# A change to a kernel

A Trainium2 kernel in raw Bass. Each change is traced through the code before it is run; then its result is given, and at the end why.

## The inputs

From the reference program:

~~~python
D_MODEL = 1024
BATCH = 1
SEQ = 512
DEPTH = 4
CHUNK = 64
N_META = 16
N_MIXERS = 4
EPS = 1e-6
NEG_INF = -1e30
ROPE_BASE = 10000.0
Q_BLOCK = 128
MLA_HEADS = 8
MLA_NOPE = 128
MLA_ROPE = 64
MLA_V = 128
MLA_QK = MLA_NOPE + MLA_ROPE
MLA_Q_LORA = 384
MLA_KV_LORA = 256
HGRN_EXPAND = 128
HGRN_HEADS = D_MODEL // HGRN_EXPAND
HGRN_DK = HGRN_EXPAND
HGRN_DV = D_MODEL // HGRN_HEADS
HGRN_CHUNK = 16
S5_GROUP = 16
S5_GROUPS = D_MODEL // S5_GROUP
S5_STATE = 64
S5_DT_MIN = 1e-3
S5_DT_MAX = 1e-1
RET_HEADS = 4
RET_DK = D_MODEL // RET_HEADS
RET_DV = 2 * RET_DK
FFN_HIDDEN = 2816
CONV_WIDTH = 3
N_MLA_L = (DEPTH + 3) // 4
N_HGRN_L = (DEPTH + 2) // 4
N_S5_L = (DEPTH + 1) // 4
N_RET_L = DEPTH // 4
kernel_name = "chunk_causal_hybrid_trunk"
F32 = jnp.float32
~~~

The reference program's inputs, by name, type and shape:

~~~text
x: float32 [1, 512, 1024]
meta_tokens: float32 [16, 1024]
norm_mix_g: float32 [4, 1024]
norm_ffn_g: float32 [4, 1024]
mla_w_down: float32 [1, 1024, 704]
mla_cq_norm_g: float32 [1, 384]
mla_ckv_norm_g: float32 [1, 256]
mla_w_uq: float32 [1, 384, 1536]
mla_w_ukv: float32 [1, 256, 2048]
mla_q_head_g: float32 [1, 192]
mla_k_head_g: float32 [1, 192]
mla_w_o: float32 [1, 1024, 1024]
hgrn_w_in: float32 [1, 1024, 4096]
hgrn_lb_logits: float32 [4, 1024]
hgrn_o_norm_g: float32 [1, 128]
hgrn_w_o: float32 [1, 1024, 1024]
s5_lam_re: float32 [1, 64, 64]
s5_lam_im: float32 [1, 64, 64]
s5_log_dt: float32 [1, 64]
s5_b_re: float32 [1, 64, 64, 16]
s5_b_im: float32 [1, 64, 64, 16]
s5_c_re: float32 [1, 64, 16, 64]
s5_c_im: float32 [1, 64, 16, 64]
s5_d: float32 [1, 1024]
s5_w_glu: float32 [1, 1024, 2048]
ret_w_in: float32 [1, 1024, 6144]
ret_gn_g: float32 [1, 2048]
ret_w_o: float32 [1, 2048, 1024]
ffn_w_up: float32 [4, 1024, 5632]
ffn_conv_w: float32 [4, 3, 5632]
ffn_conv_b: float32 [4, 5632]
ffn_w_down: float32 [4, 2816, 1024]
~~~

## The kernel

This version passes the check below. Parts that the changes do not touch are left out, as marked.

~~~python
from contextlib import ExitStack
import concourse.bass as bass
from concourse import mybir
F32 = mybir.dt.float32
F32R = mybir.dt.float32r
ALU = mybir.AluOpType
ACT = mybir.ActivationFunctionType
AX = mybir.AxisListType
P = 128
D = 1024
DT = D // P
SEQ, META = 512, 16
# ... lines 13 to 19 left out
AHEAD = 3
# ... lines 21 to 26 left out
HEADS = 8
NOPE, ROPE, VDIM = 128, 64, 128
QK = NOPE + ROPE
QL, KVL = 384, 256
FFN = 2816
KT = FFN // P
DOWN = (8, 7, 7)
RH, RDK, RDV = 4, 256, 512
# ... lines 35 to 43 left out
class Order:
    def __init__(self, sem, names, start=0):
        self.sem, self.names, self.start = sem, list(names), start
        self.index = {n: k for k, n in enumerate(self.names)}
        assert len(self.index) == len(self.names)
        self.at = 0
    def one(self, name):
        assert self.names[self.at] == name, (self.names[self.at], name)
        self.at = (self.at + 1) % len(self.names)
        return 1
    def step(self, name):
        self.one(name)
        return self.sem
    def done(self, name, round_=0):
        return round_ * len(self.names) + (self.start + self.index[name] + 1)
# ... lines 59 to 68 left out
def trunk(nc, a, stages):
# ... lines 70 to 74 left out
    with ctx:
        def sem(name):
            return ctx.enter_context(nc.semaphore(name))
# ... lines 78 to 91 left out
        hid = sb("hid", [P, KT, 2, T], F32R)
# ... lines 93 to 114 left out
        lo_ready = sem("lo_ready")
# ... lines 116 to 125 left out
        tail_hi = Order(sem("tail_hi"), ["hi"])
        tail_square = Order(sem("tail_square"), ["square"])
        tail_low = Order(sem("tail_low"), ["lo"])
        up_dve = Order(sem("up_dve"), [n for j in range(2) for n in
                                       [(n, j, s) for s in range(2) for n in ("tap0", "tap1", "conv")] + [("hidden", j)]])
        up_act = Order(sem("up_act"), [(n, j) for j in range(2) for n in ("silu", "hi")])
        up_pool = Order(sem("up_pool"), [("lo", j) for j in range(2)], start=1)
# ... lines 133 to 140 left out
        def load_unit(sp, u0, i=0, per=0):
            if u0 >= RING or per:
                sp.wait_ge(lo_ready, u0 + i * per - RING + 1)
            sp.dma_start(raw[:, u0 % RING, :], a["stream"][bass.ds(u0 + i * per, 1)].rearrange("a p n -> p (a n)"))\
              .then_inc(raw_landed[u0 % RING], 16)
        def round_unit(act, u0, i=0, per=0):
# ... lines 147 to 153 left out
        def split_unit(pool, u0, i=0, per=0):
            if u0 >= n_units and not per:
                return
            s = u0 % RING
            pool.wait_ge(hi_ready, u0 + i * per + 1)
            pool.tensor_tensor(wr[:, s, 1].rearrange("p a b -> p (a b)"), raw[:, s, :],
                               wr[:, s, 0].rearrange("p a b -> p (a b)").bitcast(F32), ALU.subtract).then_inc(lo_ready, 1)
# ... lines 161 to 197 left out
            def one(name, ins, wait=True):
                ins.then_inc(o.sem, o.one((pre, name)))
                if wait:
                    dve.wait_ge(o.sem, o.done((pre, name), r))
# ... lines 202 to 229 left out
        def first_tiles_pe(pe, n, u0, g):
            for t in range(first_tiles(n)):
                pe.wait_ge(lo_ready, u0 + t + 1)
                pe.wait_ge(tile_free, g + t - 2)
                project(pe, tile(g + 1 + t), (u0 + t) % RING, 0, split_tiles(xs, range(DT)), True, True, unit_done,
                        before={k: (tail_low.sem, tail_low.done("lo", 8 * n + k)) for k in range(DT) if t == 0})
# ... lines 236 to 258 left out
        def tail_hi_(act, n, m, made, value, i=0):
            act.wait_ge(made, value)
            if n in unsplit:
                act.sem_inc(tail_hi.sem, tail_hi.one("hi"))
                return
            act.activation(xs[:, m + 4 * i, 0], h[:, m + 4 * i], ACT.Copy, scale=gain_of(n, m, i))\
               .then_inc(tail_hi.sem, tail_hi.one("hi"))
# ... lines 266 to 270 left out
        def tail_low_(eng, n, m, i=0):
            eng.wait_ge(tail_hi.sem, tail_hi.done("hi", 8 * n + m + 4 * i))
            if n in unsplit:
                eng.sem_inc(tail_low.sem, tail_low.one("lo"))
                return
            eng.scalar_tensor_tensor(xs[:, m + 4 * i, 1], h[:, m + 4 * i], gain_of(n, m, i), xs[:, m + 4 * i, 0].bitcast(F32),
                                     ALU.mult, ALU.subtract).then_inc(tail_low.sem, tail_low.one("lo"))
        def last_stage_over(eng, n):
            eng.wait_ge(tail_sum.sem, tail_sum.done("summed", 8 * n + 7))
            eng.wait_ge(tail_low.sem, tail_low.done("lo", 8 * n + 7))
        def out_pe(pe, u0, g0, x):
            for m in range(DT):
                pe.wait_ge(lo_ready, u0 + m + 1)
# ... lines 284 to 304 left out
        def ffn_pe(pe, n, layer, u0, g0, last):
            x = split_tiles(xs, range(DT))
            ug, gg = u0, g0 + 1
            def up(s, i):
                pe.wait_ge(lo_ready, ug + s + 1 + i * 4)
# ... lines 310 to 319 left out
            pe.wait_ge(up_pool.sem, up_pool.done(("lo", 1), end - 1))
            late = {KT - 2 + j: (up_pool.sem, up_pool.done(("lo", j), end)) for j in range(2)}
            with pe.Fori(0, DT // 4) as i:
                for m in range(4):
                    pe.wait_ge(tile_free, gg + m - 3 + i * 4)
                    k0 = 0
                    for j, nb in enumerate(DOWN):
                        u = ug + 3 * m + j
                        pe.wait_ge(lo_ready, u + 1 + i * 12)
# ... lines 329 to 334 left out
        def ffn_dve(dve, n, layer, u0, g0, last):
# ... lines 336 to 340 left out
            with dve.Fori(0, KT // 2) as i:
                for j in range(2):
# ... lines 343 to 359 left out
                    dve.wait_ge(up_pool.sem, up_pool.done(("lo", j), R + i) - 1)
# ... lines 361 to 366 left out
            dve.wait_ge(up_pool.sem, up_pool.done(("lo", 1), R + KT // 2 - 1))
# ... lines 368 to 382 left out
        def ffn_act(act, n, layer, u0, g0, last):
            R = layer * (KT // 2)
            act.preload_act_table_set("silu_and_others")
            with act.Fori(0, KT // 2) as i:
                for s in range(4):
# ... lines 388 to 392 left out
                    else:
                        act.wait_ge(up_dve.sem, up_dve.done(("hidden", j), R + i))
                        act.activation(hid[:, bass.ds(i * 2 + j, 1), 0], scr[:, 3], ACT.Copy)\
                           .then_inc(up_act.sem, up_act.one(("hi", j)))
# ... lines 397 to 418 left out
        def ffn_pool(pool, n, layer, u0, g0, last):
            R = layer * (KT // 2)
            with pool.Fori(0, KT // 2) as i:
                for s in range(4):
                    split_unit(pool, u0 + AHEAD + s, i, 4)
                    j = s // 2
                    if s % 2 == 1:
                        pool.wait_ge(up_act.sem, up_act.done(("hi", j), R + i))
                        lo = hid[:, bass.ds(i * 2 + j, 1), 1].rearrange("p a b -> p (a b)")
                        hi = hid[:, bass.ds(i * 2 + j, 1), 0].rearrange("p a b -> p (a b)")
                        pool.tensor_tensor(lo, scr[:, 3], hi.bitcast(F32), ALU.subtract)\
                            .then_inc(up_pool.sem, up_pool.one(("lo", j)))
# ... lines 431 to 440 left out
        def mla(n, u0, g0):
# ... lines 442 to 507 left out
            uO = uH + HEADS
# ... lines 509 to 519 left out
            l_act = Order(sem("mla_l_act"), [("square", 3), ("square", 4), ("square", 0), ("kv", "ln"), ("kv", "exp"),
                                             ("square", 1), ("square", 2), ("hi", 3), ("hi", 4), ("square", 5),
                                             ("q", "ln"), ("q", "exp"), ("hi", 0), ("hi", 1), ("hi", 2)])
# ... lines 523 to 532 left out
            a_act = Order(sem("mla_a_act"), ["exp0", "seen", "exp1", "exp2", "copy0", "exp3", "copy1", "hi0", "copy2", "hi1", "hi2", "copy3"])
# ... lines 534 to 538 left out
            m_act = Order(sem("mla_m_act"), ["exp", "copy", "hi"])
            m_dve = Order(sem("mla_m_dve"), ["max", "less", "total", "inverse", "prob", "lo"])
# ... lines 541 to 544 left out
            def over(s, h):
                return {"V": lambda: (v_act, h + 1), "kn": lambda: (p_act.sem, p_act.done("kn", h)),
                        "qn": lambda: (p_act.sem, p_act.done("qn", h)), "qr": lambda: (p_dve.sem, p_dve.done("rot", h)),
                        "SUM": lambda: (p_dve.sem, p_dve.done("x", h)), "SPK": lambda: (p_scaled.sem, p_scaled.done("kr", h)),
                        "SPQ": lambda: (p_scaled.sem, p_scaled.done("qr", h)), "S0": lambda: (a_act.sem, a_act.done("seen", h)),
                        "S1": lambda: (a_act.sem, a_act.done("exp1", h)), "S2": lambda: (a_act.sem, a_act.done("exp2", h)),
                        "S3": lambda: (a_act.sem, a_act.done("exp3", h)), "T0": lambda: (a_act.sem, a_act.done("copy0", h)),
                        "T1": lambda: (a_act.sem, a_act.done("copy1", h)), "T2": lambda: (a_act.sem, a_act.done("copy2", h)),
                        "T3": lambda: (a_act.sem, a_act.done("copy3", h)), "O0": lambda: (a_dve.sem, a_dve.done("lo0", h)),
                        "O1": lambda: (a_dve.sem, a_dve.done("lo1", h)), "O2": lambda: (a_dve.sem, a_dve.done("lo2", h)),
                        "O3": lambda: (a_dve3.sem, a_dve3.done("lo3", h)), "TM": lambda: (m_act.sem, m_act.done("copy")),
                        "OM": lambda: (m_dve.sem, m_dve.done("lo"))}[s]()
            def pe_(pe):
# ... lines 558 to 568 left out
                def values(b):
                    g = gV + b
                    if b < 4:
                        pe.wait_ge(tile_free, g - 3)
                    else:
                        pe.wait_ge(v_act, 1)
                    R, q0 = (P if b < QB else META), first(b)
                    for k in range(2):
                        if b == 0:
                            pe.wait_ge(lo_ready, uV + k + 1)
                            pe.wait_ge(l_dve.sem, l_dve.done(("lo", 3 + k)))
                        for p, (w, v) in enumerate(((0, 0), (1, 0), (0, 1))):
                            for half in range(2):
                                mm = pe.matmul(ps[0:R, g % 4, half], split[3 + k][v][:, q0:q0 + R],
                                               wr[:, (uV + k) % RING, w, 4 * half:4 * half + 4].rearrange("p a b -> p (a b)"),
                                               start=k == 0 and p == 0, stop=k == 1 and p == 2)
                        if b == QB and k == 0:
                            mm.then_inc(unit_done, 1)
                    mm.then_inc(v_pe if b < QB else unit_done, 1)
                cq, ckv = [split[t] for t in range(3)], [split[t] for t in (3, 4)]
                lows = {k: (l_dve.sem, l_dve.done(("lo", k))) for k in range(3)}
                def key_(h):
                    free("kn", h)
                    pe.wait_ge(lo_ready, uH + h + 1)
# ... lines 593 to 619 left out
                def scores(b, h):
                    j, K, q0 = h % 2, keys(b), first(b)
                    free(f"S{b}", h)
                    f = line(f"S{b}", h)
# ... lines 624 to 634 left out
                    mm.then_inc(a_pe.sem, a_pe.one(f"S{b}"))
# ... lines 636 to 642 left out
                def output(b, h):
                    free(f"O{b}", h)
                    f = line(f"O{b}", h)
                    pe.wait_ge(a_act.sem, a_act.done(f"copy{b}", h))
# ... lines 647 to 650 left out
                    pe.matmul(f[:, 0:P], vt[0:META, QB, d], pt[b % 2][0:META, (b + 1) * P:(b + 2) * P], start=False, stop=True)\
                      .then_inc(o.sem, o.one(f"O{b}"))
# ... lines 653 to 666 left out
                def out_part(m, h, ks):
                    if ks[0] == 0:
                        free(f"out{m}", h)
                        pe.wait_ge(lo_ready, uO + m + 1)
                    for k in ks:
                        for p, (w, v) in enumerate(((0, 0), (0, 1), (1, 0))):
                            for q in range(2):
                                mm = pe.matmul(pair(f"out{m}", h)[:, q], wr[:, (uO + m) % RING, w, k], hid[:, k, v, q * HALF:(q + 1) * HALF],
# ... lines 675 to 700 left out
                def last_cycle(h):
# ... lines 702 to 715 left out
                    pe.wait_ge(m_dve.sem, m_dve.done("lo"))
# ... lines 717 to 724 left out
                for t in range(first_tiles(n), 6):
                    pe.wait_ge(lo_ready, u0 + t + 1)
# ... lines 727 to 735 left out
                for b in range(2):
                    values(b)
                latent_spread("q", gL + 1)
                for b in range(2, 5):
                    values(b)
# ... lines 741 to 753 left out
                for m in range(2, DT):
                    pe.wait_ge(lo_ready, uO + m + 1)
                    pe.wait_ge(tile_free, gO + m - 3)
                    project(pe, tile(gO + m), (uO + m) % RING, 0, split_tiles(hid, range(HEADS)), True, True, unit_done)
# ... lines 758 to 766 left out
            def dve_(dve):
# ... lines 768 to 781 left out
                def norm(name, g):
# ... lines 783 to 787 left out
                    for t in range(a0, a1):
                        dve.wait_ge(l_act.sem, l_act.done(("hi", t)))
                        dve.tensor_tensor(split[t][1], lat[t], split[t][0].bitcast(F32), ALU.subtract)\
                           .then_inc(l_dve.sem, l_dve.one(("lo", t)))
# ... lines 792 to 803 left out
                dve.sem_inc(tile_free, 1)
# ... lines 805 to 817 left out
                dve.sem_inc(tile_free, 1)
                dve.wait_ge(l_dve.sem, l_dve.done(("lo", 2)))
# ... lines 820 to 842 left out
                def look(b, h):
                    dve.wait_ge(a_pe.sem, a_pe.done(f"S{b}", h))
                    dve.reduce_max(stat[:, 8 * b:8 * b + 1], line(f"S{b}", h)[:, 0:keys(b)], AX.X, negate=True)\
                       .then_inc(a_dve.sem, a_dve.one(f"max{b}"))
                def share(b, h):
                    K = keys(b)
                    dve.wait_ge(a_act.sem, a_act.done(f"exp{b}", h))
# ... lines 850 to 853 left out
                def low(b, h):
                    q0 = first(b)
                    hi_, o = (a_act3, a_dve3) if b == 3 else (a_act, a_dve)
                    dve.wait_ge(hi_.sem, hi_.done(f"hi{b}", h))
                    dve.tensor_tensor(hid[:, h, 1, q0:q0 + P], line(f"O{b}", h)[:, 0:P], hid[:, h, 0, q0:q0 + P].bitcast(F32),
                                      ALU.subtract).then_inc(o.sem, o.one(f"lo{b}"))
                def meta_softmax(h):
                    three = seen.rearrange("p (a b) -> p a b", b=META)
                    each = lambda v: v.rearrange("p (a b) -> p a b", b=1).broadcast_to([META, HEADS, META])
                    dve.wait_ge(a_act.sem, a_act.done("seen", h))
# ... lines 864 to 875 left out
                def meta_low(h):
                    three = lambda v: v.rearrange("p (a b) -> p a b", b=META)
                    dve.wait_ge(m_act.sem, m_act.done("hi"))
                    dve.tensor_tensor(hid[:, 0:HEADS, 1, 0:META], three(line("OM", h)[:, 0:HEADS * META]),
                                      hid[:, 0:HEADS, 0, 0:META].bitcast(F32), ALU.subtract).then_inc(m_dve.sem, m_dve.one("lo"))
# ... lines 881 to 887 left out
                for h in range(HEADS):
# ... lines 889 to 896 left out
                    if h:
                        low(3, h - 1)
# ... lines 899 to 910 left out
                    low(0, h)
# ... lines 912 to 914 left out
                    low(1, h)
                    low(2, h)
# ... lines 917 to 920 left out
                low(3, HEADS - 1)
                dve.wait_ge(a_dve3.sem, a_dve3.done("lo3", HEADS - 1))
                dve.sem_inc(tile_free, gO - gV)
                out_dve(dve, n + 1, uO, gO)
            def act_(act):
# ... lines 926 to 928 left out
                def one(o, name, out, x, func, **kw):
                    act.activation(out, x, func, **kw).then_inc(o.sem, o.one(name))
# ... lines 931 to 938 left out
                def square(t):
                    round_unit(act, u0 + DOWN_ORDER.index(t) + AHEAD)
# ... lines 941 to 945 left out
                def high(t):
                    act.wait_ge(l_dve.sem, l_dve.done(("norm", t)))
                    one(l_act, ("hi", t), split[t][0], lat[t], ACT.Copy)
                def values(b):
                    if b < QB:
                        act.wait_ge(v_pe, b + 1)
                    else:
                        act.wait_ge(unit_done, uV + 2)
                    R = P if b < QB else META
                    act.activation(vt[0:R, b], flat(gV + b)[0:R], ACT.Copy).then_inc(v_act, 1)
# ... lines 956 to 958 left out
                round_unit(act, u0 + 3 + AHEAD)
# ... lines 960 to 967 left out
                values(0)
                values(1)
                for t in range(3):
                    high(t)
                for b in range(2, 5):
                    values(b)
                round_unit(act, uV + AHEAD)
                round_unit(act, uV + 1 + AHEAD)
# ... lines 976 to 993 left out
                def soft(b, h):
# ... lines 995 to 998 left out
                    one(a_act, f"exp{b}", prob[b][:, 0:K], line(f"S{b}", h)[:, 0:K], ACT.Exp, bias=stat[:, 8 * b:8 * b + 1],
                        accum_out=stat[:, 8 * b + 2:8 * b + 3])
                    if b == 0:
                        one(a_act, "seen", seen[:, h * META:(h + 1) * META], line("S0", h)[0:META, K:K + META], ACT.Copy)
                def copy(b, h):
                    act.wait_ge(a_pe.sem, a_pe.done(f"T{b}", h))
                    if b >= 2:
                        act.wait_ge(a_pe.sem, a_pe.done(f"O{b - 2}", h))
# ... lines 1007 to 1010 left out
                    one(a_act, f"copy{b}", pt[b % 2][:, 0:(b + 2) * P], line(f"T{b}", h)[:, 0:(b + 2) * P], ACT.Copy)
                def high_out(b, h):
                    q0 = first(b)
                    made, o = (a_pe3, a_act3) if b == 3 else (a_pe, a_act)
                    act.wait_ge(made.sem, made.done(f"O{b}", h))
                    one(o, f"hi{b}", hid[:, h, 0, q0:q0 + P], line(f"O{b}", h)[:, 0:P], ACT.Copy)
                for h in range(2):
                    round_unit(act, uH + h + AHEAD)
# ... lines 1019 to 1022 left out
                for h in range(HEADS):
# ... lines 1024 to 1036 left out
                    if more:
                        query(h + 2)
                        round_unit(act, uH + h + 2 + AHEAD)
# ... lines 1040 to 1048 left out
                    if last:
                        act.wait_ge(m_pe.sem, m_pe.done("OM"))
                        one(m_act, "hi", hid[:, 0:HEADS, 0, 0:META],
# ... lines 1052 to 1056 left out
                out_act(act, n + 1, uO, gO)
            def pool_(pool):
                for u in range(u0, uO):
                    split_unit(pool, u + AHEAD)
                out_pool(pool, n + 1, uO)
            return {"pe": pe_, "dve": dve_, "act": act_, "pool": pool_}
        def hgrn(n, u0, g0):
            C, NC = 16, T // 16
            names = ("q16", "kinv", "kt16", "q32", "k32", "q64", "k64", "q128", "k128", "vfm", "gate", "qraw", "sigq",
                     "fg", "kk", "G", "E", "Ei", "Et", "graw", "sigg", "o", "sqo", "ms", "fac", "masks")
# ... lines 1067 to 1079 left out
            A_SEQ = ["VK", "M", "OM", ("S", 0), ("S", 1), ("O", 0), ("S", 2), ("O", 1), ("S", 3), ("O", 2), ("O", 3),
                     "sq", "Q", "N", "F"]
            X_SEQ = ["VK", "M", "f'", "OM", ("S", 0), "e1'", "e2'", "q'", ("S", 1), ("O", 0), ("S", 2), ("O", 1), ("S", 3),
                     "ri'", ("O", 2), ("O", 3), "sq", "rg'", "e3'", "e4'", "Q", "i'", "g'", "N", "F", "e5'"]
            NO_TILE = ("e1", "e2", "e3", "e4", "e5", "ri", "rg", "sq", "Q", "F")
# ... lines 1085 to 1097 left out
            uO = u0 + 4 * HEADS
            UNIT_OF = {"f": 0, "q": 1, "i": 2, "g": 3}
            SPLIT = 3
            ROUNDED = {"ri": "i", "rg": "g"}
            def walk(eng, project_, attend):
                for s, _, g in prologue:
                    project_(s, 0, 0, g)
                with eng.Fori(0, HEADS - 1) as i:
                    for s, next_, g in body:
                        if next_:
                            project_(s, 1, i, g)
                        else:
                            attend(s, 0, i, g)
                for s, _, g in epilogue:
                    attend(s, HEADS - 1, 0, g)
# ... lines 1113 to 1118 left out
            p_dve = Order(sem("hgrn_p_dve"), ["forget", "k", "G", "tail", "q", "q16", "kinv", "kt16",
                                              "d16", "d32", "d64", "d128", "q32", "k32", "q64", "k64", "q128", "k128", "gate"])
            a_pe = Order(sem("hgrn_a_pe"), [s for s in A_SEQ if s not in ("sq", "F")])
            a_dve = Order(sem("hgrn_a_dve"),
# ... lines 1123 to 1129 stand in the diff
                def proj(s, r, i, g):
                    if s in NO_TILE or s in ("f", "q") and r == 0:
                        return
                    pe.wait_ge(lo_ready, u0 + 4 * r + UNIT_OF[s] + 1 + i * 4)
                    pe.wait_ge(tile_free, g - 3 + i * PER)
                    slot = (u0 + UNIT_OF[s]) % RING
                    if r and s == "i":
                        project(pe, tile(g), slot, 0, x[:SPLIT], True, False)
                        for b in range(2, QB):
                            output(b, 0, i, g_of(("O", b), g))
                        project(pe, tile(g), slot, SPLIT, x[SPLIT:], False, True, unit_done)
                        squares(i, g)
                    else:
                        project(pe, tile(g), slot, 0, x, True, True, unit_done)
                def squares(R, g):
                    pe.wait_ge(a_act.sem, a_act.done("sqo", R))
                    sums_pe(pe, g_of(("O", QB - 1), g), SUMS, [(b_["sqo"], P)]).then_inc(a_pe.sem, a_pe.one("Q"))
                def output(b, r, i, g):
# ... lines 1148 to 1151 left out
                    pe.wait_ge(tile_free, g_of(("S", b - 1) if b else "OM", g) + 1 + i * PER)
                    pe.matmul(f[:, 0:P], vt[:, b * P:(b + 1) * P], at_[b % 2], start=True, stop=False)
                    pe.matmul(f[:, 0:P], state[b], b_["q128"][:, c], start=False, stop=True)\
                      .then_inc(a_pe.sem, a_pe.one(("O", b)))
                def attend(s, r, i, g):
                    if s in ("sq", "F"):
# ... lines 1158 to 1162 left out
                    if s[0] == "O" and s != "OM":
# ... lines 1164 to 1190 left out
                    elif s[0] == "S":
# ... lines 1192 to 1194 left out
                            mm = pe.matmul(f[:, lv * P:(lv + 1) * P], b_[k_][:, c], b_[q_][:, c], start=True, stop=True)
                        if b < QB - 1:
                            pe.wait_ge(tile_free, g_of("VK", g) + 1 + i * PER)
                            mm = pe.matmul(f[:, 512:640], kt[:, b * P:(b + 1) * P], vt[:, b * P:(b + 1) * P],
# ... lines 1199 to 1205 stand in the diff
                return [x for t, next_, x in seq if t == s and not next_][0]
            def dve_(dve):
                dve.wait_ge(consts_in, 48)
                L4 = [lg[:, 8 * k:8 * k + 8] for k in range(4)]
# ... lines 1210 to 1216 left out
                for k in range(4):
                    small(f"sub{k}", L4[k], lm, ALU.subtract, L4[k])
# ... lines 1219 to 1234 left out
                def proj(s, r, i, g):
                    R = r + i
                    if s in UNIT_OF:
                        dst = {"f": "fg", "q": "qraw", "i": "vfm", "g": "graw"}[s]
                        dve.wait_ge(unit_done, u0 + 4 * r + UNIT_OF[s] + 1 + i * 4)
                        dve.tensor_tensor(halves(b_[dst]), tile(g), halves(rstd[:]), ALU.mult).then_inc(tile_free, 1)
                    elif s == "e1":
                        dve.wait_ge(p_act.sem, p_act.done("sigf", R))
                        dve.tensor_scalar(b_["fg"], b_["fg"], lb1[:, bass.ds(R, 1)], lb[:, bass.ds(R, 1)], ALU.mult, ALU.add)\
# ... lines 1244 to 1247 left out
                    elif s == "e2":
# ... lines 1249 to 1253 left out
                        tt(b_["Et"].rearrange("p (a b) -> p a b", b=C), Gv[:, :, C - 1:C].broadcast_to([P, NC, C]), Gv,
                           ALU.subtract, "tail")
# ... lines 1256 to 1259 left out
                        tt(b_["q16"], b_["qraw"], b_["E"], ALU.mult, "q16")
                        tt(b_["kinv"], b_["kk"], b_["Ei"], ALU.mult, "kinv")
                        tt(b_["kt16"], b_["kk"], b_["Et"], ALU.mult, "kt16")
                    elif s == "e5":
# ... lines 1264 to 1269 stand in the diff
                        dve.wait_ge(p_dve.sem, p_dve.done("d16", R))
                        pair = lambda d: d.rearrange("p (a b) -> p a b", b=2)
                        dd = [pair(d16[:, 1:33]), pair(d32), pair(d64)]
                        for name, src, dst in (("d32", dd[0], d32), ("d64", dd[1], d64), ("d128", dd[2], d128)):
                            tt(dst, src[:, :, 0], src[:, :, 1], ALU.mult, name)
                            dve.wait_ge(p_dve.sem, p_dve.done(name, R))
                        for lv, (w, src, dst) in enumerate(((16, ("q16", "kt16"), ("q32", "k32")),
                                                            (32, ("q32", "k32"), ("q64", "k64")),
                                                            (64, ("q64", "k64"), ("q128", "k128")))):
                            nb = SEQ // (2 * w)
                            if lv:
                                dve.wait_ge(p_act.sem, p_act.done(src[1], R))
                                dve.wait_ge(p_dve.sem, p_dve.done(src[1], R))
                            tt(v(dst[0], w)[:, :, 1], v(src[0], w)[:, :, 1], dd[lv][:, :, 0:1].broadcast_to([P, nb, w]),
# ... lines 1284 to 1290 stand in the diff
                        dve.wait_ge(a_act.sem, a_act.done("vt", R))
                        dve.tensor_copy(kt[:, 0:512], f[:, 512:1024]).then_inc(tile_free, 1)
                    elif s == "M":
                        dve.wait_ge(a_pe.sem, a_pe.done(s, R))
                        dve.tensor_copy(vt[0:META, 512:640], f[0:META, 0:P]).then_inc(a_dve.sem, a_dve.one("vtm"))
# ... lines 1296 to 1304 left out
                    elif s == "Q":
                        dve.wait_ge(a_pe.sem, a_pe.done(s, R))
                        gq = g_of(("O", QB - 1), g)
                        mean_rsqrt(dve, gq, [SUMS], P, root, b_["sqo"], a_dve, "f", R, free=gq + 1 + i * PER)
                    elif s == "N":
                        dve.wait_ge(a_pe.sem, a_pe.done(s, R))
                        dve.scalar_tensor_tensor(halves(b_["o"]), halves(b_["o"]), g_o, tile(g), ALU.mult, ALU.mult)\
# ... lines 1312 to 1318 stand in the diff
                        b = s[1]
                        dve.wait_ge(a_pe.sem, a_pe.done(s, R))
                        if b:
                            dve.wait_ge(a_dve.sem, a_dve.done(("at", b - 1), R))
                        masked = dve.tensor_tensor(mk, f[:, 0:512], b_["masks"][:, 0:512], ALU.mult)
                        if b < QB - 1:
                            masked.then_inc(a_dve.sem, a_dve.one(("mk", b)))
                            dve.wait_ge(tile_free, g_of(("S", b - 1) if b else "OM", g) + 1 + i * PER)
# ... lines 1327 to 1334 left out
                    else:
                        b = s[1]
                        c = slice(META + b * P, META + (b + 1) * P)
                        dve.wait_ge(a_pe.sem, a_pe.done(s, R))
                        out = dve.tensor_copy(b_["o"][:, c], f[:, 0:P])
                        if b < QB - 1:
# ... lines 1341 to 1346 stand in the diff
                last_stage_over(act, n)
                act.dma_start(b_["masks"][:, 0:512], a["hgrn_masks"]).then_inc(consts_in, 16)
                act.dma_start(scan_mask, a["hgrn_scan"]).then_inc(consts_in, 16)
                act.dma_start(misc[:, 336:372], a["hgrn_par"]).then_inc(consts_in, 16)
# ... lines 1351 to 1356 left out
                def proj(s, r, i, g):
                    R = r + i
                    unit = ROUNDED[s] if r and s in ROUNDED else None if r and s in ROUNDED.values() else s
                    if unit in UNIT_OF:
                        round_unit(act, u0 + 4 * r + UNIT_OF[unit] + AHEAD, i, 4)
                    if s in ("f", "q", "g"):
                        act.wait_ge(tile_free, g + 1 + i * PER)
                        src = {"f": "fg", "q": "qraw", "g": "graw"}[s]
                        dst = {"f": "fg", "q": "sigq", "g": "sigg"}[s]
                        f(b_[dst], b_[src], ACT.Sigmoid, "sig" + s)
                        if s == "f":
                            act.preload_act_table_set("natural_log_exp_and_others")
                    elif s == "e1":
                        act.wait_ge(p_dve.sem, p_dve.done("k", R))
                        f(b_["fg"], b_["fg"], ACT.Ln, "ln")
                    elif s == "e2":
                        act.wait_ge(p_dve.sem, p_dve.done("tail", R))
                        f(b_["E"], b_["G"], ACT.Exp, "E")
                        f(b_["Ei"], b_["G"], ACT.Exp, "Ei", scale=-1.0)
                        f(b_["Et"], b_["Et"], ACT.Exp, "Et")
                    elif s == "e4":
                        act.wait_ge(p_dve.sem, p_dve.done("kt16", R))
                        for w, src, dst in ((16, ("q16", "kt16"), ("q32", "k32")), (32, ("q32", "k32"), ("q64", "k64")),
                                            (64, ("q64", "k64"), ("q128", "k128"))):
                            if w > 16:
                                act.wait_ge(p_dve.sem, p_dve.done(src[1], R))
                                act.wait_ge(p_act.sem, p_act.done(src[1], R))
                            f(v(dst[0], w)[:, :, 0], v(src[0], w)[:, :, 0], ACT.Copy, dst[0])
                            f(v(dst[1], w)[:, :, 1], v(src[1], w)[:, :, 1], ACT.Copy, dst[1])
                        f(b_["k128"][:, 0:META], b_["kt16"][:, 0:META], ACT.Copy, "k128m")
                def attend(s, r, i, g):
                    R = r + i
                    if s == "VK":
                        act.wait_ge(a_pe.sem, a_pe.done(s, R))
                        f(vt[:, 0:512], flat(g)[:, 0:512], ACT.Copy, "vt", a_act)
                    elif s == "sq":
                        act.wait_ge(a_dve.sem, a_dve.done("o3", R))
                        f(b_["sqo"], b_["o"], ACT.Square, "sqo", a_act)
                    elif s == "F":
                        act.wait_ge(a_dve.sem, a_dve.done("gated", R))
                        hi = hid[:, bass.ds(R, 1), 0].rearrange("p a b -> p (a b)")
                        f(hi, b_["fac"], ACT.Copy, "hi", a_act)
# ... lines 1399 to 1417 stand in the diff
            if "s5" not in stages:
                return {}
            NPAIR, C = D // 32, 4
            NC = T // C
# ... lines 1422 to 1434 left out
            KT = [take(Q * P).rearrange("p (q s) -> p q s", q=Q) for _ in range(2)]
# ... lines 1436 to 1490 left out
            g_act = Order(sem("s5_g_act"), [("hi", m) for m in range(DT)])
            g_dve = Order(sem("s5_g_dve"), [("lo", m) for m in range(DT)])
            o_act = sem("s5_gate")
            def pe_(pe):
# ... lines 1495 to 1569 left out
                for m in range(2 * DT):
                    pe.wait_ge(lo_ready, u0 + m + 1)
                    pe.wait_ge(tile_free, gO + m - 3)
                    project(pe, tile(gO + m), (u0 + m) % RING, 0, split_tiles(hid, range(DT)), True, True, unit_done,
                            {k: (g_dve.sem, g_dve.done(("lo", k))) for k in range(DT) if m == 0})
            def setup_dve(dve):
# ... lines 1576 to 1584 left out
                def exp(v, out, x):
                    ts((v, "k"), kk, x, LOG2E, ROUND, ALU.mult, ALU.add)
                    ts((v, "int"), kk, kk, ROUND, None, ALU.subtract, None)
# ... lines 1588 to 1605 left out
                ts("int", kk, kk, ROUND, None, ALU.subtract, None)
# ... lines 1607 to 1615 left out
                ts("are1", are, pre[:, 1], 1.0, None, ALU.subtract, None)
# ... lines 1617 to 1621 left out
                tt("num_im", zim, zim, t0, ALU.subtract)
# ... lines 1623 to 1633 left out
                tt("p2r", pre[:, 2], t0, t1, ALU.subtract)
# ... lines 1635 to 1639 left out
                tt(("p4", "r"), pre[:, 3:5], tw[0][:, 0:2], tw[1][:, 0:2], ALU.subtract)
                tt(("p4", "i"), pni[:, 3:5], tw[2][:, 0:2], tw[3][:, 0:2], ALU.add)
                ts("pnr", pnr, pre, -1.0, None, ALU.mult, None)
                for k in range(2):
# ... lines 1644 to 1646 left out
                    tt((f"sq{k}", "c"), cs, t0, t1, ALU.subtract)
# ... lines 1648 to 1661 left out
                tt(("f", "im"), fim, tw[2], tw[3], ALU.subtract)
                tt(("f", "ni"), fni, tw[3], tw[2], ALU.subtract)
            SHARE = {0: PIECES[0:3], 1: PIECES[3:5], 2: PIECES[5:7], 3: PIECES[7:9], 4: PIECES[9:11], 5: PIECES[11:12]}
            def setup_turns(dve, m):
                for lv, k in SHARE.get(m, ()):
# ... lines 1667 to 1672 left out
                    ops = ((c1, c0, cN, ALU.mult), (t, s0, sN, ALU.mult), (c1, c1, t, ALU.subtract),
# ... lines 1674 to 1699 left out
            def dve_(dve):
                norm_dve(dve, n, g0, scr[:, 0, 32:])
                def one(o, name, ins):
                    ins.then_inc(o.sem, o.one(name))
# ... lines 1704 to 1740 left out
                def low(t):
                    dve.wait_ge(g_act.sem, g_act.done(("hi", t)))
                    dve.tensor_tensor(hid[:, t, 1], gel, hid[:, t, 0].bitcast(F32), ALU.subtract)\
                       .then_inc(g_dve.sem, g_dve.one(("lo", t)))
# ... lines 1745 to 1753 left out
                def scans(t, between):
# ... lines 1755 to 1758 left out
                    one(o, "wi", dve.tensor_tensor(turned[:, im], turned[:, im], crossed[:, re], ALU.subtract))
# ... lines 1760 to 1788 left out
                for t in range(DT):
# ... lines 1790 to 1795 left out
                    if t:
                        low(t - 1)
                low(DT - 1)
# ... lines 1799 to 1818 left out
            def act_(act):
# ... lines 1820 to 1856 left out
                def outputs(t):
                    act.wait_ge(y_pe, t + 1)
                    if t:
                        act.wait_ge(g_dve.sem, g_dve.done(("lo", t - 1)))
# ... lines 1861 to 1864 left out
                    act.activation(hid[:, t, 0], gel, ACT.Copy).then_inc(g_act.sem, g_act.one(("hi", t)))
# ... lines 1866 to 1884 left out
                for m in range(DT):
                    round_unit(act, u0 + 2 * m + AHEAD)
# ... lines 1887 to 1890 left out
                    round_unit(act, u0 + 2 * m + 1 + AHEAD)
                    tail_hi_(act, n + 1, m, tile_free, gO + 2 * m + 2)
                    tail_square_(act, n + 1, m)
            def pool_(pool):
# ... lines 1895 to 1920 left out
                for m in range(DT):
                    split_unit(pool, u0 + 2 * m + AHEAD)
                    split_unit(pool, u0 + 2 * m + 1 + AHEAD)
            return {"pe": pe_, "dve": dve_, "act": act_, "pool": pool_,
                    "setup": (load_lam, setup_act, setup_dve, setup_turns)}
        def ret(n, u0, g0):
# ... lines 1927 to 1940 left out
            fac, mu = work[:, 26], work[:, 27]
# ... lines 1942 to 1956 left out
            uX, uO = u0 + 12, u0 + 12 + 16 * (RH - 1)
            def walk(eng, project_, attend, out):
                for k, s in enumerate(PROJ):
                    project_(s, 0, 0, u0 + k, g0 + 1 + k)
                def sums(i):
                    for k, s in enumerate(HEAD):
                        if s[-1] == "'":
                            project_(s[:-1], 1, i, uX + UNIT[s[:-1]], gX + k)
                        else:
                            attend(s, 0, i, gX + k, HEAD)
                with eng.Fori(0, RH - 2) as i:
                    sums(i)
                    for m in range(DT):
                        out(m, 0, i, uX + 12 + m // 2, gX + len(HEAD) + m)
                sums(RH - 2)
                for k, s in enumerate(END):
                    if s[0] == "w":
                        m = int(s[1])
                        out(m, 0, RH - 2, uX + 12 + m // 2, gE + k - (RH - 2) * PER)
                    else:
                        attend(s, RH - 1, 0, gE + k, END)
                for m in range(DT):
                    out(m, RH - 1, 0, uO + m // 2, gO + m)
# ... lines 1980 to 1983 left out
            a_act = Order(sem("ret_a_act"), ["VA", "VB"] + [f"sq{t}" for t in range(4)] +
                          [f"hi{t}" for t in range(4)])
# ... lines 1986 to 1988 left out
            a_pool = Order(sem("ret_a_pool"), [f"lo{t}" for t in range(4)])
            out_even = sem("ret_out_even")
            def pe_(pe):
                first_tiles_pe(pe, n, u0, g0)
                x = split_tiles(xs, range(DT))
                def proj(s, r, i, u, g):
                    if s in ("q0", "q1") and r == 0:
                        return
                    pe.wait_ge(lo_ready, u + 1 + i * 16)
                    pe.wait_ge(tile_free, g - 3 + i * PER)
                    project(pe, tile(g), u % RING, 0, x, True, True, unit_done)
                    if r and s == "v3":
                        spread(i, g - 1)
                def spread(R, g):
                    pe.wait_ge(a_dve.sem, a_dve.done(("f", LAST), R))
                    spread_pe(pe, g, fac[:, 0:QUARTER]).then_inc(a_pe.sem, a_pe.one("SPREAD"))
                def attend(s, r, i, g, seq):
# ... lines 2006 to 2047 left out
                def out(m, r, i, u, g):
                    split = {k: (a_pool.sem, a_pool.done(f"lo{k}", r + i)) for k in range(4) if m == 0}
                    if m % 2 == 0:
                        pe.wait_ge(lo_ready, u + 1 + i * 16)
# ... lines 2052 to 2059 left out
            def dve_(dve):
                norm_dve(dve, n, g0)
                def one(order, name, ins):
                    ins.then_inc(order.sem, order.one(name))
# ... lines 2064 to 2074 left out
                def proj(s, r, i, u, g):
                    R = r + i
                    dst = {"q0": ra, "q1": rb, "k0": ra, "k1": rb}.get(s)
                    if dst is None:
                        dst = (vfm if s[0] == "v" else gate)[int(s[1])]
                    dve.wait_ge(unit_done, u + 1 + i * 16)
                    if s == "q0":
                        dve.wait_ge(tab_in, 16 * r + 16 + i * 16)
                    dve.tensor_tensor(halves(dst), tile(g), halves(rstd[:]), ALU.mult).then_inc(tile_free, 1)
                    if s in ("q1", "k1"):
                        dve.wait_ge(tile_free, g + 1 + i * PER)
                    if s == "q1":
                        rope("q", qrot, R)
                    elif s == "k1" and r == 0:
                        rope("k", krot, R)
                def attend(s, r, i, g, seq):
                    R = r + i
                    f = flat(g)
                    dve.wait_ge(a_pe.sem, a_pe.done(s, R))
                    if s in ("VA", "VB"):
                        dve.wait_ge(a_act.sem, a_act.done(s, R))
                        dve.tensor_copy(vtok[:, 1 + 2 * (s == "VB")], f[:, 512:1024]).then_inc(tile_free, 1)
                    elif s == "VM":
                        dve.tensor_copy(vtok[0:META, 4], f[0:META, 0:512]).then_inc(tile_free, 1)
                    elif s == "SM":
                        one(a_dve, "SM", dve.tensor_copy(stm[:, 0:SEQ], f[0:META, 0:512]))
                        dve.tensor_tensor(stm[:, SEQ:T], f[0:META, 512:512 + META], mask[0:META, 0:META], ALU.mult)\
                           .then_inc(tile_free, 1)
                    elif s[0] == "S":
                        b = int(s[1])
                        w = SEQ - b * P
                        one(a_dve, f"S{b}", dve.tensor_tensor(st[b], f[:, 0:w], mask[:, 0:w], ALU.mult))
                        dve.tensor_tensor(st[b + 1], f[:, 512:512 + w - P], mask[:, 0:w - P], ALU.mult).then_inc(tile_free, 1)
                    elif s[0] == "O":
                        t = int(s[1])
                        one(a_dve, f"o{t}", dve.tensor_copy(o[t][:, 0:META], f[:, 512:512 + META]))
                        dve.tensor_copy(o[t][:, META:], f[:, 0:SEQ]).then_inc(tile_free, 1)
                        if t == 3:
                            dve.wait_ge(tile_free, g + 1 + i * PER)
                            for k in range(3):
                                one(a_dve, f"s{k}", dve.tensor_tensor(fac, o[0] if k == 0 else fac, o[k + 1], ALU.add))
                                dve.wait_ge(a_dve.sem, a_dve.done(f"s{k}", R))
                    elif s == "MEAN":
                        dve.tensor_scalar(halves(mu), tile(g), 1.0 / RDV, None, ALU.mult).then_inc(tile_free, 1)
                        dve.wait_ge(tile_free, g + 1 + i * PER)
                        for t in range(4):
                            one(a_dve, f"d{t}", dve.tensor_tensor(o[t], o[t], mu, ALU.subtract))
                        if r == 0:
                            rope("k", krot, 1 + i)
                    else:
                        mean_rsqrt(dve, g, [SUMS], RDV, fac[:, 0:QUARTER], ub[:, 1, 2:], a_dve, "f", R)
                        finish(dve, R, g, i)
                def squares(R):
                    for k in range(3):
                        dve.wait_ge(a_act.sem, a_act.done(f"sq{k + 1}", R))
# ... lines 2130 to 2170 left out
            def act_(act):
# ... lines 2172 to 2177 left out
                def proj(s, r, i, u, g):
                    round_unit(act, u + AHEAD, i, 16)
                    if s[0] == "g":
                        t = int(s[1])
                        act.wait_ge(tile_free, g + 1 + i * PER)
                        f(gate[t], gate[t], ACT.Silu, f"silu{t}", p_act)
                    if r and s == "g0":
                        highs(i)
# ... lines 2186 to 2189 left out
                def attend(s, r, i, g, seq):
                    R = r + i
                    if s in ("VA", "VB"):
                        act.wait_ge(a_pe.sem, a_pe.done(s, R))
                        f(vtok[:, 2 * (s == "VB")], flat(g)[:, 0:512], ACT.Copy, s)
                        if s == "VA" and r == 0:
                            act.wait_ge(p_dve.sem, p_dve.done("k2", R))
                            act.dma_start(tab, a["ret_tab"][bass.ds(i + 1, 1)].rearrange("a p c t -> p (a c) t"))\
                               .then_inc(tab_in, 16)
                    elif s == "MEAN":
                        for t in range(4):
                            act.wait_ge(a_dve.sem, a_dve.done(f"d{t}", R))
                            f(scr[:, t], o[t], ACT.Square, f"sq{t}")
                def out(m, r, i, u, g):
                    if m % 2 == 0:
                        round_unit(act, u + AHEAD, i, 16)
                    if m == DT - 1 and isinstance(i, int) and r == 0:
                        act.wait_ge(unit_done, uO)
# ... lines 2208 to 2212 left out
            def pool_(pool):
                def lows(R):
                    for t in range(4):
                        pool.wait_ge(a_act.sem, a_act.done(f"hi{t}", R))
                        pool.tensor_tensor(hid[:, t, 1], o[t], hid[:, t, 0].bitcast(F32), ALU.subtract)\
                            .then_inc(a_pool.sem, a_pool.one(f"lo{t}"))
                def proj(s, r, i, u, g):
                    split_unit(pool, u + AHEAD, i, 16)
                    if r and s == "g0":
                        lows(i)
# ... lines 2223 to 2233 left out
        def _(sp):
# ... lines 2235 to 2248 left out
            for m in range(DT):
                sp.wait_ge(tile_free, g0 + LAST_TILES[kind] + m + 1)
                if kind != "ffn" or DEBUG:
                    sp.wait_ge(tail_low.sem, tail_low.done("lo", 8 * len(at) + m))
# ... lines 2253 to 2262 left out
        def _(dve):
            dve.sem_inc(tile_free, 4)
# ... lines 2265 to 2307 left out
        def _(pool):
            pool.sem_inc(up_pool.sem, 1)
# ... lines 2310 to 2317 left out
def _mla_units(z):
# ... lines 2319 to 2325 left out
    values = _blocks(ukv[:, :, NOPE:].reshape(KVL, HEADS * VDIM))
# ... lines 2327 to 2381 left out
def _ret_units(z):
# ... lines 2383 to 2386 left out
    proj = [[_unit(b) for b in list(q[2 * h:2 * h + 2]) + list(k[2 * h:2 * h + 2]) +
# ... lines 2388 to 2472 left out
~~~

## The check

Each version is built for the chip and then run in the instruction-level simulator with its race detector on. The run must end, and the outputs must be finite and agree with the reference within bounds. A version can fail by a data race, a semaphore race, a deadlock, NaN or inf, wrong values, a read of memory that it has not written, or a refusal by the build. The simulator fills memory that was never written with NaN and refuses most reads of bytes that still belong to an earlier tile.

## Change 1, to the kernel above

~~~diff
--- before.py
+++ after.py
@@ -1123,7 +1123,7 @@
                           ["vtm", "ktm", "om", ("mk", 0), ("at", 0), ("mk", 1), ("at", 1), ("mk", 2), ("at", 2),
                            ("at", 3), "o3"] + [("f", s) for s in RSQRT[1:]] + ["gated"])
             a_act = Order(sem("hgrn_a_act"), ["vt", "sqo", "hi"])
-            a_pool = Order(sem("hgrn_a_pool"), ["lo"], start=1)
+            a_low = Order(sem("hgrn_a_low"), ["lo"])
             def pe_(pe):
                 first_tiles_pe(pe, n, u0, g0)
                 x = split_tiles(xs, range(DT))
@@ -1199,7 +1199,7 @@
                                            start=True, stop=True)
                     mm.then_inc(a_pe.sem, a_pe.one(s))
                 walk(pe, proj, attend)
-                pe.wait_ge(a_pool.sem, a_pool.done("lo", HEADS - 1))
+                pe.wait_ge(a_low.sem, a_low.done("lo", HEADS - 1))
                 out_pe(pe, uO, gO, split_tiles(hid, range(HEADS)))
             def g_of(s, g):
                 seq = epilogue if g >= gX + PER * (HEADS - 1) else body
@@ -1264,6 +1264,9 @@
                         dve.wait_ge(p_act.sem, p_act.done("sigg", R))
                         tt(b_["gate"], b_["graw"], b_["sigg"], ALU.mult, "gate")
                         dve.wait_ge(p_dve.sem, p_dve.done("gate", R))
+                        if r:
+                            split_unit(dve, u0 + 4 * r + UNIT_OF["g"] + AHEAD, i, 4)
+                            low(i)
                     elif s == "e4":
                         dve.tensor_copy(d16, b_["E"].rearrange("p (a b) -> p a b", b=C)[:, :, C - 1])\
                            .then_inc(p_dve.sem, p_dve.one("d16"))
@@ -1284,7 +1287,19 @@
                                ALU.mult, dst[0])
                             tt(v(dst[1], w)[:, :, 0], v(src[1], w)[:, :, 0], dd[lv][:, :, 1:2].broadcast_to([P, nb, w]),
                                ALU.mult, dst[1])
+                def low(R):
+                    dve.wait_ge(a_act.sem, a_act.done("hi", R))
+                    hi = hid[:, bass.ds(R, 1), 0].rearrange("p a b -> p (a b)")
+                    lo = hid[:, bass.ds(R, 1), 1].rearrange("p a b -> p (a b)")
+                    dve.tensor_tensor(lo, b_["fac"], hi.bitcast(F32), ALU.subtract).then_inc(a_low.sem, a_low.one("lo"))
+                SPLIT_BEHIND = {("S", 0): "f", ("S", 2): "q", ("O", 3): "i"}
                 def attend(s, r, i, g):
+                    attend_(s, r, i, g)
+                    if not r and s in SPLIT_BEHIND:
+                        split_unit(dve, u0 + 4 + UNIT_OF[SPLIT_BEHIND[s]] + AHEAD, i, 4)
+                    if r and s == "F":
+                        low(r)
+                def attend_(s, r, i, g):
                     R = r + i
                     f = flat(g)
                     if s == "VK":
@@ -1312,7 +1327,6 @@
                            .then_inc(tile_free, 1)
                         dve.wait_ge(tile_free, g + 1 + i * PER)
                     elif s == "F":
-                        dve.wait_ge(a_pool.sem, a_pool.done("lo", R) - 1)
                         tt(b_["fac"], b_["o"], b_["gate"], ALU.mult, "gated", a_dve)
                         dve.wait_ge(a_dve.sem, a_dve.done("gated", R))
                     elif s[0] == "S":
@@ -1341,6 +1355,7 @@
                             out.then_inc(tile_free, 1)
                         else:
                             out.then_inc(a_dve.sem, a_dve.one("o3"))
+                dve.wait_ge(lo_ready, u0 + 4 + AHEAD)
                 walk(dve, proj, attend)
                 out_dve(dve, n + 1, uO, gO)
             def act_(act):
@@ -1399,19 +1414,9 @@
                 walk(act, proj, attend)
                 out_act(act, n + 1, uO, gO)
             def pool_(pool):
-                pool.sem_inc(a_pool.sem, 1)
-                def proj(s, r, i, g):
-                    unit = ROUNDED[s] if r and s in ROUNDED else None if r and s in ROUNDED.values() else s
-                    if unit in UNIT_OF:
-                        split_unit(pool, u0 + 4 * r + UNIT_OF[unit] + AHEAD, i, 4)
-                def attend(s, r, i, g):
-                    if s == "F":
-                        pool.wait_ge(a_act.sem, a_act.done("hi", r + i))
-                        hi = hid[:, bass.ds(r + i, 1), 0].rearrange("p a b -> p (a b)")
-                        lo = hid[:, bass.ds(r + i, 1), 1].rearrange("p a b -> p (a b)")
-                        pool.tensor_tensor(lo, b_["fac"], hi.bitcast(F32), ALU.subtract)\
-                            .then_inc(a_pool.sem, a_pool.one("lo"))
-                walk(pool, proj, attend)
+                for k in range(4):
+                    split_unit(pool, u0 + k + AHEAD)
+                pool.wait_ge(lo_ready, uO + AHEAD)
                 out_pool(pool, n + 1, uO)
             return {"pe": pe_, "dve": dve_, "act": act_, "pool": pool_}
         def s5(n, u0, g0):
~~~

### Trace

1. The diff, hunk by hunk.
 - 1123: semaphore `a_pool` (start=1) becomes `a_low` (start=0), with the one name "lo".
 - 1199: the PE's wait before `out_pe` moves to `a_low`.
 - 1264: in `e5`, for r=1, DVE runs `split_unit` for the g unit and then `low(i)`. It touches `raw`, `wr`, `hi_ready`, `lo_ready`, `hid`, `fac`.
 - 1284: new `low(R)`, `SPLIT_BEHIND` and an `attend` wrapper. DVE splits after ("S",0), ("S",2) and ("O",3) in the loop, and calls `low(r)` after the epilogue's F.
 - 1312: F loses the wait on `a_pool`.
 - 1341: DVE waits for `lo_ready` ≥ u0+4+AHEAD before `walk`.
 - 1399: Pool does four splits, waits for `lo_ready` ≥ uO+AHEAD, then runs `out_pool`.

2. `a_low` counts. `done("lo", R)` = R·1 + (0+0+1) = R+1. `low` runs for R=0..6 in the loop's `e5'` and for R=7 after the epilogue's F, eight increments in all. The PE waits for `done("lo", 7)` = 8. Only DVE increments it, so the count is exact.

3. Does `low(i)` in `e5'` read the right `fac`? `X_SEQ` ends "N", "F", "e5'", so F of head i writes `fac`, then DVE waits for `gated`. ACT waits for `gated`, writes `hi`, and `low` waits for `a_act.done("hi", R)`. The next writer of `fac` is F of head i+1 on DVE, one loop trip later. The removed wait kept DVE from overwriting `fac` while Pool still read it. That reader now sits on DVE, with many DVE instructions and completion waits between it and the next F. ACT's read of `fac` is finished by the `hi` wait inside `low`. The removed wait is covered.

4. Operands. `split_unit(dve, ...)` issues `tensor_tensor` with fp32 inputs in SBUF, and `low` does the same on `hid` and `fac`. VectorE takes two SBUF tensors, and both span all partitions from 0, so they start in one quadrant. Legal.

5. Unit coverage. Pool splits u0+3, u0+4, u0+5, u0+6. DVE splits, for trip i, u0+7+4i (f), u0+8+4i (q), u0+9+4i (i) and u0+10+4i (g). First trip: u0+7..u0+10. Middle trip i=3: u0+19..u0+22. Last trip i=6: u0+31..u0+34. uO = u0+32, so Pool's wait is for `lo_ready` ≥ u0+35, which is exactly "unit u0+34 split". `out_pool` then follows. No unit is missed or split twice, and the counter changes hands at ordered points both ways.

6. In the loop, can the DVE splits starve anyone? ACT rounds unit u0+7+4i at `f'`, ahead of ("S",0). It rounds the i unit at `ri'`, before ("O",3), and the g unit at `rg'`, before `e5'`. The PE's `g'` wants `lo_ready` ≥ u0+8+4i, that is unit u0+7+4i, split behind ("S",0), well before. The PE's `f'` of trip i+1 wants u0+9+4i, unit u0+8+4i, split behind ("S",2) of trip i. The loop body shows no cycle in the printed sequence.

7. The prologue: can DVE's new wait before `walk` be met? It is `dve.wait_ge(lo_ready, u0 + 4 + AHEAD)` = u0+7, so unit u0+6 must be split. Pool does that in `split_unit(pool, u0 + 3 + AHEAD)`, which first waits for `hi_ready` ≥ u0+7. Unit u0+6 must therefore have been rounded by ACT.

8. Where does ACT round unit u0+6? In `proj`, `round_unit(act, u0 + 4 * r + UNIT_OF[unit] + AHEAD, i, 4)` with r=0: f gives u0+3, q u0+4, i u0+5, g u0+6. Right after f's rounding comes `act.wait_ge(tile_free, g + 1 + i * PER)`, since s is "f". The same wait follows q. So ACT passes f only when the f tile has been freed.

9. Who frees the f tile? DVE's `proj("f", 0, 0, g)`: `dve.tensor_tensor(halves(b_[dst]), tile(g), ...).then_inc(tile_free, 1)`. That call is inside `walk(dve, proj, attend)`, after the new wait. As for numbers, `dve.sem_inc(tile_free, 4)` at the start and the PE's `tile_free ≥ g - 3` fit a count of g+1 once tile g is freed. The f tile is the first projection tile, g0+1 by `tile(g + 1 + t)` in `first_tiles_pe`, so ACT wants g0+2. With the norm's tile g0 freed, the counter stands at g0+1. Each printed `tile_free` increment is on DVE.

10. Could another prologue order avoid it? The prologue list is in left-out lines. But `hi_ready` and `lo_ready` are counts in unit order, so f (unit u0+3) has to be rounded ahead of g (u0+6). The PE skips f and q for r=0 because `first_tiles_pe` makes those tiles first. ACT's f wait thus stands before the g rounding whatever is placed between. The body of `round_unit` is not printed, but Pool's wait for `hi_ready` and its read of `wr[:, s, 0]` place the rounding there.

11. The cycle: DVE waits for `lo_ready` u0+7. Pool waits for `hi_ready` beyond u0+4, since only unit u0+3 has been rounded. ACT waits for `tile_free` for the f tile. DVE would give that inside `walk`. ACT and DVE are in-order queues, so neither passes its wait. In the old code Pool did every split of this layer and DVE had no such wait, so the chain ran freely.

12. Weighing. `low`, the unit counts and the loop splits hold up. The handover wait in front of `walk` asks for four roundings, three of which lie behind DVE work that the wait itself blocks. It depends on no timing, and is met at the start of the hgrn layer, before any wrong value or race could appear. The forecast is a deadlock.

Verdict before the run: it deadlocks (chance of passing: 3 in 100).

### Result

The version deadlocked.

~~~text
DeadlockException: Deadlock detected!
simulate(): machine quiescent with 14 timeline(s) still parked — deadlock:
  Core 0: DVE waits for PL, PL waits for ACT, ACT waits for DVE.
  The program has branches, so an instruction said to be still to come may never run.
  Core 0: DVE is stuck at I-12810 (EventSemaphore, just before kernel.py:1240): lo_ready (Sem105) is 96 and must be >= 99. PL I-17944 (TensorTensor, kernel.py:159) would add 1, but PL is stuck at it; 135 more instructions would add to
~~~

## Trying a fix

Step 11 found this cycle. The message fits u0 = 92: DVE needs `lo_ready` 99, which is u0 + 4 + AHEAD, and it stands at 96. Pool's stuck TensorTensor, for unit u0+4, would make 97. The wait must follow the prologue but precede DVE's first split; the message's tail is cut.

~~~diff
--- before.py
+++ after.py
@@ -1268,4 +1268,6 @@
                             split_unit(dve, u0 + 4 * r + UNIT_OF["g"] + AHEAD, i, 4)
                             low(i)
+                        else:
+                            dve.wait_ge(lo_ready, u0 + 4 + AHEAD)
                     elif s == "e4":
                         dve.tensor_copy(d16, b_["E"].rearrange("p (a b) -> p a b", b=C)[:, :, C - 1])\
@@ -1356,5 +1358,4 @@
                         else:
                             out.then_inc(a_dve.sem, a_dve.one("o3"))
-                dve.wait_ge(lo_ready, u0 + 4 + AHEAD)
                 walk(dve, proj, attend)
                 out_dve(dve, n + 1, uO, gO)
~~~

In the prologue's `e5`, DVE has already waited for "sigg", which ACT issues after rounding g's unit u0+6. Pool can then finish its fourth split, so the moved wait for u0+7 is met and still orders Pool's increments before DVE's first split. The prologue list is left out, but the "gate" order implies `e5` there. The main remaining risk is a fault in the untested loop, through left-out scratch aliases or waits; the printed order shows none. Chance of passing: 84 in 100.

The patched version passed the check.

The run confirms that the moved wait in `e5` is met and that the loop splits and `low` pass with it; the patched version was not run on a chip. The patch cures the fault: the handover order stays, and the printed lines show nothing of the change given up. The try said that the wait must follow the prologue, which is stricter than needed: the patch puts it inside the prologue. It has to follow only the DVE work that ACT needs before it rounds unit u0+6, and to precede DVE's first split. That the prologue holds `e5` rested on a left-out list, and the pass agrees with it.

## Why change 1 failed

The deciding rule comes from the code: each wait's only supplier lies behind the next engine's wait. The Trainium skill's PSUM page gives these three engines strict FIFO queues, so a chip would hang too (not run). Before the change DVE entered `walk` without waiting for Pool's splits, so the f tile was always freed. That ACT stands at exactly that `tile_free` wait is likely; the message does not name it.

The trace in hindsight. Steps 7 to 11 decided it, and they hold. The DVE units u0+7 to u0+34 and the closing u0+35 also recount.

Steps 8 and 10 rested on left-out lines, the body of `round_unit` and the prologue list; the reported value and the ring agree with both. Step 9 assumed the norm's tile count, which does not alter the ring. The patched version settles the doubts of steps 3, 5 and 6 for the simulator: `low`, the DVE splits and Pool's closing wait stand there unchanged.

To carry over. When work on a shared counter is handed from one engine to another, and a wait is added for the handover, list every increment it needs and check that none depends, through other engines, on work the waiting engine issues after that wait.
